# A change to a kernel

A Trainium2 kernel in raw Bass. Each change is traced through the code before it is run; then its result is given, and at the end why.

## The inputs

From the reference program:

~~~python
D_MODEL = 1024
BATCH = 1
SEQ = 512
DEPTH = 1
MEM_LEN = 256
CONV_CH = D_MODEL
CONV_K = 31
DIFF_HEADS = D_MODEL // 128
DIFF_HEAD_DIM = 64
DIFF_V_DIM = 2 * DIFF_HEAD_DIM
DIFF_WIDTH = DIFF_HEADS * DIFF_V_DIM
X_HEADS = 4
X_HEAD_DIM = D_MODEL // X_HEADS
X_WIDTH = X_HEADS * X_HEAD_DIM
N_BRANCH = 3
Q_BLOCK = 128
IN_SIZES = (
    2 * CONV_CH,
    CONV_CH,
    DIFF_WIDTH,
    DIFF_WIDTH,
    DIFF_WIDTH,
    DIFF_WIDTH,
    X_WIDTH,
    X_WIDTH,
    N_BRANCH * D_MODEL,
)
IN_COLS = sum(IN_SIZES)
IN_SPLITS = tuple(int(c) for c in np.cumsum(IN_SIZES)[:-1])
MIX_A = D_MODEL // 2
MIX_B = D_MODEL - MIX_A
CHUNK = 128
A_GROUPS = 4
A_GROUP_DIM = MIX_A // A_GROUPS
B_HEAD_DIM = 64
B_HEADS = MIX_B // B_HEAD_DIM
LORA_W = 64
LORA_A = 64
LORA_G = 160
RWKV_COLS = 3 * MIX_B + LORA_W + LORA_A + LORA_G
IN_COLS_2 = 2 * MIX_A + RWKV_COLS
FFN_HIDDEN = ((8 * D_MODEL + 3 * 256 - 1) // (3 * 256)) * 256
ALPHA = (2 * DEPTH) ** 0.25
LN_EPS = 1e-5
def setup_inputs(seed=0):
    out = dict(first_inputs(seed))
    for name, value in second_inputs(seed + 1).items():
        if name != "x":
            out[name + "_2"] = value
    return out
def setup_inputs(seed=0):
    import zlib
    import numpy as np
    out = dict(_drawn_inputs(seed))
    spreads = {}
    factors = {'mem_norm_g': 8.0,
     'conv_dw_b': 7.106,
     'conv_ln_g': 5.176,
     'conv_ln_b': 31.511,
     'diff_qn_g': 4.538,
     'diff_kn_g': 4.833,
     'lambda_q1': 3.237,
     'lambda_q2': 200.0,
     'diff_subln_g': 4.407,
     'x_qn_g': 8.0,
     'x_kn_g': 8.0,
     'emb_ln_b_2': 2.793,
     'b_ada_2': 4.839,
     'sg_ln_g_2': 29.589,
     'sg_ln_b_2': 64.0,
     'b_s_2': 7.138,
     'w_up_2': 8.0,
     'a0_2': 8.0,
     'a_up_2': 3.065,
     'k_k_2': 182.474,
     'k_a_2': 8.0,
     'r_k_2': 3.428,
     'lnx_g_2': 28.423,
     'lnx_b_2': 64.0,
     'ln1_b_2': 2.82,
     'ln2_b_2': 2.905}
    for name, (base, spread) in spreads.items():
        noise = np.random.default_rng([zlib.crc32(name.encode()), seed]).standard_normal(out[name].shape)
        drawn = base * np.exp(spread * noise) if base else spread * noise
        out[name] = __import__('jax').numpy.asarray(drawn.astype(out[name].dtype))
    for name, factor in factors.items():
        out[name] = (out[name] * factor).astype(out[name].dtype)
    return out
~~~

## The kernel

This version passes the check below. Parts that the changes do not touch are left out, as marked.

~~~python
import itertools
import math
import numpy as np
import concourse.bass as bass
from concourse import mybir
FP32 = mybir.dt.float32
FP32R = mybir.dt.float32r
ACT = mybir.ActivationFunctionType
ALU = mybir.AluOpType
AX = mybir.AxisListType.X
P = 128
D = 1024
S = 512
M = 256
KT = D // P
TT = S // P
# ... lines 17 to 20 left out
HALF = 64
# ... lines 22 to 24 left out
MIX = D // 2
FW = MIX // P
# ... lines 27 to 29 left out
CHUNK = 64
NC = S // CHUNK
UNIT = 1024
OFFSET = 64
MASKED = -1e30
LOG2_SHIFT = 20
LN_EXP = "natural_log_exp_and_others"
# ... lines 37 to 46 stand in the diff
SUM_OF = {"T2": "S2", "T3": "S3", "T1": "S1", "B22": "S4"}
AHEAD = 4
GATES_AT = 17
ROW_SPOT = {"emb": "even", "ln1": "odd", "ln2": "even", "sg": "sg"}
Y_AT_STEP = {8: (0, 1), 9: (2,), 10: (3,), 11: (4,), 12: (5,), 13: (6,)}
COLUMN_VECTORS = [
    ("norm_g", D), ("mem_norm_g", D), ("conv_dw_b", D), ("conv_ln_g", D), ("conv_ln_b", D),
    ("diff_qn_g", HALF), ("diff_kn_g", HALF), ("diff_subln_g", P), ("x_qn_g", X_DIM), ("x_kn_g", X_DIM),
    ("emb_ln_g_2", D), ("emb_ln_b_2", D), ("mu_shift_2", 1824), ("w0_2", MIX), ("a0_2", MIX),
# ... lines 56 to 76 left out
        for pair in range(KT // 2):
# ... lines 78 to 92 left out
        for half, pair in KEY_PAIRS.get(n, ()):
# ... lines 94 to 148 left out
    def up(self, *key):
        self.count += self.step
        if self.counting:
            assert key not in self.value, key
            self.value[key] = self.count
        assert self.value[key] == self.count, key
        return self.sem, self.step
    def at(self, *key):
        return self.sem, self.value.get(key, 1) if self.counting else self.value[key]
# ... lines 158 to 162 left out
    def up(self):
        self.count += 1
        return self.sem, 1
# ... lines 166 to 172 left out
    def take(self, engine, signal, *key):
        if self.free is not None:
            engine.wait_ge(*self.free[0].at(*self.free[1]))
        self.free = (signal, key)
        return self.ap
# ... lines 178 to 180 left out
    def take(self, engine, use, signal, *key):
        place = self.places[self.uses % len(self.places)]
        self.uses += 1
        assert self.of.get(use, place.ap) is place.ap, use
        self.of[use] = place.ap
        return place.take(engine, signal, *key)
# ... lines 187 to 195 left out
class Map:
    def __init__(self, nc, at, end):
        self.nc, self.at, self.end = nc, at, end
    def __call__(self, name, shape, dtype=FP32):
        size = 4 * math.prod(shape[1:])
        size = -(-size // 32) * 32
        assert self.at + size <= self.end, (name, self.at + size - self.end)
        got = self.nc.alloc_sbuf_tensor_at(name, shape, dtype, offset=self.at)
        self.at += size
        return got
    def pair(self, name, shape):
        return self(name + "_hi", shape, FP32R), self(name + "_lo", shape, FP32R)
def view(t):
    return t.bitcast(FP32)
def interleave(*tasks):
    tasks = list(tasks)
    while tasks:
        for task in list(tasks):
            if next(task, tasks) is tasks:
                tasks.remove(task)
def build(nc, dram, out):
# ... lines 217 to 231 left out
    def chain(name):
        chains.append(Chain(nc.alloc_semaphore(name)))
        return chains[-1]
# ... lines 235 to 247 left out
    here = Map(nc, parts_at + OFFSET, usable.at)
    half_weights = [here.pair(f"half_weight{n}", [P, UNIT]) for n in range(SPLIT)]
    scratch = [usable(f"scratch{n}", [P, S]) for n in range(8)]
# ... lines 251 to 258 left out
    Y_AT = usable.at
    H_AT = Y_AT + 16384 + OFFSET
    B_AT = H_AT + 32768
    M_AT = B_AT + 32768
    END = nc.sbuf_usable_end
    here = Map(nc, Y_AT, H_AT)
    y_T = here("y_T", [P, KT, S])
    assert parts_at % 512 == H_AT % 512
    here = Map(nc, H_AT, B_AT)
    h_T = here.pair("h_T", [P, KT, S])
    here = Map(nc, B_AT, M_AT)
# ... lines 270 to 272 left out
    here = Map(nc, B_AT, M_AT)
# ... lines 274 to 279 left out
    here = Map(nc, cross_at, END)
    u_pad = [here(f"conv_in{n}", [P, PAD + S]) for n in range(2)]
    here = Map(nc, cross_at, END)
# ... lines 283 to 289 left out
    here = Map(nc, mem_at, kx_at)
    junk = here("junk", [P, D])
    here = Map(nc, mem_at, kx_at)
    q_x = [here.pair(f"q_x{n}", [P, 2, S]) for n in range(2)]
    here = Map(nc, kx_at, vx_at)
    x_in = [here(f"x_in{t}", [P, D]) for t in range(TT)]
    here = Map(nc, vx_at, END)
    mem_in = [here(f"mem_in{t}", [P, D]) for t in range(MT)]
    here = Map(nc, cross_at, END)
# ... lines 299 to 307 left out
    here = Map(nc, qd_at, END)
    late_gates = [here(f"late_gate{n}", [P, S]) for n in range(4)]
    second = Map(nc, M_AT, END)
    x_rows = [second(f"x_rows{t}", [P, D]) for t in range(TT)]
    const_at = second.at
    lora_in = second("lora_in", [P, S])
    gd_T = second("gd_T", [P, 2, S])
    lora_w = second("lora_w", [P, MIX])
    g_up = second("g_up", [P, 2, MIX])
    keep = second("keep", [P, S])
    mask = second("mask", [P, 2 * CHUNK])
# ... lines 319 to 332 stand in the diff
    here = Map(nc, B_AT, M_AT)
    h2_T = here.pair("h2_T", [P, KT, S])
    here = Map(nc, Y_AT + OFFSET, H_AT)
    y_a = here.pair("y_a", [P, FW, S])
    here = Map(nc, H_AT, B_AT)
    AR = here("AR", [P, FW, 2, S])
# ... lines 339 to 355 stand in the diff
    here, there = Map(nc, Y_AT, H_AT), Map(nc, B_AT, M_AT)
    early_parts = {label: (here if n < 2 else there).pair(f"early_weight{n}", [P, UNIT]) for n, label in enumerate(EARLY)}
    here = Map(nc, H_AT, B_AT)
    h3_T = here.pair("h3_T", [P, KT, S])
    here = Map(nc, const_at, END)
# ... lines 361 to 368 left out
    here = Map(nc, B_AT, M_AT)
# ... lines 370 to 372 left out
    here = Map(nc, Y_AT + OFFSET, H_AT)
# ... lines 374 to 379 left out
    here = Map(nc, B_AT + 16384, M_AT)
    h3_full = here("h3_full", [P, KT, S])
    here = Map(nc, Y_AT, H_AT)
    full_sums = {name: here(f"full_sum_{name}", [P, KT // 2, M]) for name in ("S1", "S2", "S3")}
    full_sums["S4"] = full_sums["S1"]
    here = Map(nc, H_AT, B_AT)
    last_squares = here("last_squares", [P, D])
    there = Map(nc, sums_at, sums_end)
    hidden_hi_of = [there(f"hidden_hi{n}", [P, S], FP32R) for n in range(16)]
    hidden_hi_of += [here(f"hidden_hi{n}", [P, S], FP32R) for n in range(16, FT)]
    banks = [nc.alloc_psum_tensor(f"bank{n}", [P, 512], FP32) for n in range(8)]
    bank_places = [Place(bank[:, :]) for bank in banks]
    def bank_ring(numbers):
# ... lines 393 to 399 stand in the diff
    conv_places, silu_ring = ring([bank[:, :] for bank in banks[4:6]]), ring([bank[:, :] for bank in (banks[7], banks[5])])
    wide = bank_ring((0, 1, 2, 4, 5, 6, 7))
    seven_places = {part: bank_ring((n,)) for part, n in (("B11", 0), ("T2", 1), ("T3", 2), ("T1", 4), ("T4", 5))}
    whole_places = {"ffn_g": bank_ring((3,)), "ffn_u": bank_ring((6,))}
    gate_places = bank_ring((7,))
    half_places, last_places = bank_ring((0, 1, 2, 3)), bank_ring((3, 4, 5, 6, 7, 0, 1, 2))
    places = [Place(t[:, :]) for t in (*scratch, *more)]
    def place_ring(numbers, extra=()):
        rings.append(Ring([places[n] for n in numbers] + [Place(t[:, :]) for t in extra]))
        return rings[-1]
    conv_gate_ring, sq_ring, conv_r_ring = place_ring((0, 1)), place_ring((2, 3, 4, 6, 7)), place_ring((5,))
    norm_ring, norm_ring_q = place_ring((8, 9)), place_ring((8, 9))
    x_gate_ring, p_ring, merge_ring = place_ring((0, 1, 2, 3)), place_ring((4, 5, 6, 7)), place_ring((8, 9, 10, 0, 1))
    norm_ring_d, d_gate_ring, o_ring = place_ring((0, 1)), place_ring((2, 3)), place_ring((4,))
    last_merge_ring = place_ring((0, 1), late_gates)
# ... lines 415 to 423 stand in the diff
    for n in range(SPLIT):
        slot = half_weights[n]
        half_slots += [tuple(t[:, half * S:(half + 1) * S] for t in slot) for half in range(2)]
    half_slots.append(tuple(t[:, :] for t in last_part))
    f_logw, f_wall, f_total, s_sq = scratch[0], scratch[3], scratch[5], scratch[4:6]
    gate_tiles = {2: scratch[0:2], 5: scratch[5:7]}
    def column(name, n=0):
        at = COLUMN_AT[name] + n
# ... lines 432 to 442 left out
    class Mix:
        def __init__(self, part):
            self.part = part
        def __getitem__(self, key):
            lanes, k, tokens = key
# ... lines 448 to 505 left out
    sg_mixed, sg_out, ya_hi, ya_lo = signal("sg_mixed"), signal("sg_out"), signal("ya_hi"), signal("ya_lo")
    shift_own, shift_done, lora_ready = signal("rwkv_own_token"), signal("rwkv_shifted"), signal("lora_ready")
    pe_f, act_f, dve_f = signal("feature_pe"), signal("feature_act"), signal("feature_dve")
# ... lines 509 to 524 left out
    def mm3(pe, o, lhs, rhs, start, stop, onto=False):
        pe.matmul(o, lhs[0], rhs[0], start=start, stop=False, skip_group_check=onto)
        pe.matmul(o, lhs[0], rhs[1], start=False, stop=False, skip_group_check=onto)
        return pe.matmul(o, lhs[1], rhs[0], start=False, stop=stop, skip_group_check=onto)
    def activate(act, o, i, func, bias=0.0, scale=1.0, accum=None):
        if func in (ACT.Exp, ACT.Ln) and table[0] != LN_EXP:
            act.preload_act_table_set(LN_EXP)
            table[0] = LN_EXP
        elif func not in (ACT.Exp, ACT.Ln, ACT.Copy, ACT.Square, ACT.Identity):
            table[0] = func
        if accum is None:
            return act.activation(o, i, func, bias=bias, scale=scale)
        return act.activation(o, i, func, bias=bias, scale=scale, accum_out=accum)
# ... lines 538 to 549 left out
    def feed_hi(act, count=1):
        for _ in range(count):
# ... lines 552 to 559 left out
            elif plan[u][0] == EARLY[2]:
                act.wait_ge(*yb_lo.at(FW - 1))
# ... lines 562 to 568 left out
        return weight_lo_pool.at(u) if u in by_pool else weight_lo.at(u)
# ... lines 570 to 732 left out
    def feature_unit(pe, label, bank, rhs, width=S, mid=None, ready=None, mid_at=KT // 2):
# ... lines 734 to 744 left out
    def first_units(pe, what, labels, rhs):
# ... lines 746 to 748 left out
        def products(g, features):
            tokens = turned_columns(g)
# ... lines 751 to 819 left out
        for pair in range(KT // 2):
            pe_turn_pair(pe, what, tiles, g, pair)
    def pe_first_unit(pe, label):
        bank, (hi, lo) = unit_bank(pe, label), parts[turn_of[index[label]]]
        def products(g, k):
            tokens = turned_columns(g)
# ... lines 826 to 828 left out
        for pair in range(KT // 2):
# ... lines 830 to 866 left out
        bank = square_places.take(pe, "conv_sq", conv_r) if g == 0 else square_places["conv_sq"]
# ... lines 868 to 890 left out
        for half, pair in KEY_PAIRS.get(n, ()):
# ... lines 892 to 912 left out
        bank = side.take(pe, ("xs", h, t), expd, "x", h, t)
# ... lines 914 to 920 left out
        bank = side.take(pe, ("xt", h, t), p_lo, "x", h, t)
# ... lines 922 to 926 left out
        bank = side.take(pe, ("xo", h, c), o_gated, "x", h, c)
# ... lines 928 to 1000 left out
        bank = side.take(pe, ("dt", h, t), p_lo, "d", h, t)
# ... lines 1002 to 1006 left out
        bank = side.take(pe, ("do", h), o_normed, h)
# ... lines 1008 to 1015 left out
        bank = stats.take(pe, ("do", h), o_r, h)
# ... lines 1017 to 1019 left out
        bank = stats.take(pe, (what, h), norm_r, what, h)
# ... lines 1021 to 1093 left out
    def pe_second_in(pe):
# ... lines 1095 to 1097 left out
        out_banks = []
        for pair in range(KT // 2):
            token_unit(pe, ("pv", 0), pair, out_banks, h2_T, lambda t: side.take(pe, ("pv", t), sg_gelu, t))
        head = head_features(lambda f: pe_features(pe, f), lambda f: pe_tokens(pe, f))
        for i, n in enumerate(SHIFT_ORDER):
# ... lines 1103 to 1109 stand in the diff
                for g in range(4):
# ... lines 1111 to 1123 stand in the diff
        bank = feature_banks(f).take(pe, ("a", f), act_f, f, "a")
        pe.matmul(bank, lora_w[HALF:P, cols], lora_in[HALF:P, :], start=True, stop=True).then_inc(*pe_f.up(f, "a"))
        yield
        bank = stats.take(pe, ("kk", f), dve_f, f, "clamped")
        pe.wait_ge(*act_f.at(f, "sq"))
        pe.matmul(bank, ones_head[:, :], f_sq[f][:, :], start=True, stop=True).then_inc(*pe_f.up(f, "kk"))
# ... lines 1130 to 1132 left out
        yield
        yield
        yield
    def pe_tokens(pe, f):
        bank = stats.take(pe, ("bonus", f), dve_f, f, "bonus")
# ... lines 1138 to 1144 stand in the diff
                pe.wait_ge(*shift_done.at(8 + f))
            for i in range(TT):
                done = pe.transpose(bank[:, cut(i)], source[:, cut(i)], ident[:, :])
            done.then_inc(*pe_f.up(f, "tok", n))
            if n % 2:
                yield
    def pe_square(pe, bank, lhs, rhs, m, rows, lanes):
        return pe.matmul(bank[lanes, cut(m, CHUNK)], lhs(m, rows), rhs(m, rows), start=True, stop=True)
    def pe_squares(pe, bank, lhs, rhs, crossed=False, turned=False):
# ... lines 1154 to 1157 left out
    def pe_level(pe, banks, Y, V, table, crossed):
        for m in range(8):
            for part in range(2):
                rows = cut(part ^ crossed, CHUNK)
# ... lines 1162 to 1175 left out
    def pe_chunks(pe, f):
        LM0, LM1, X, Y, V, AL = work[f % 2]
        K_tok, V_tok = tokens[f % 2]
        table, masked, rows_of, identity = chunk_parts(f)
        pe.wait_ge(*dve_f.at(f, "K"))
        def matrices(source):
            pair = [wide.take(pe, ("LM", f, source, j), dve_c, f, "masked", source, j) for j in range(2)]
            for n in range(TT):
# ... lines 1184 to 1190 stand in the diff
        matrices(0)
        yield
        for level in range(6):
            bank = wide.take(pe, ("V", f, level), dve_c, f, "V", level)
            if level == 0:
# ... lines 1196 to 1219 left out
            pe.wait_ge(*act_f.at(f, "tok", 3))
# ... lines 1221 to 1226 left out
        pair = [wide.take(pe, ("GH", f, half), (act_c, dve_c)[half], f, "GH", half) for half in range(2)]
# ... lines 1228 to 1238 left out
        pair = [wide.take(pe, ("QP", f, part), dve_c, f, "Q", part) for part in range(2)]
        pe.wait_ge(*act_c.at(f, "GH", 0))
        pe.wait_ge(*dve_c.at(f, "GH", 1))
        for n in range(TT):
            for j in range(2):
                for part in range(2):
                    m, lanes, heads = TT * j + n, cut(part, CHUNK), head_rows(j)
# ... lines 1246 to 1249 left out
        pair = [wide.take(pe, ("ZY", f, part), act_c, f, "y0", part) for part in range(2)]
        for first, second in (("BH", "KV"), ("HR", "VR")):
            for n in range(TT):
                for name in (first, second):
                    for j in range(2):
                        for part in range(2):
                            m, lanes, heads = TT * j + n, cut(part, CHUNK), head_rows(j)
# ... lines 1257 to 1270 left out
    def pe_states(pe, f):
        P_T, Z = chunk_state[f % 2]
        Q_f, y0 = AR[:, f, 1, :], k_T[:, f, :]
        for c in range(1, NC - 1):
# ... lines 1275 to 1280 left out
            for j in range(2):
                heads = head_rows(j)
# ... lines 1283 to 1285 left out
        bank = state_banks(f).take(pe, ("later", f), dve_s, f, "later")
        pe.wait_ge(*dve_s.at(f, "state", NC - 2))
        pe.wait_ge(*dve_c.at(f, "Q", 1))
        for c in range(1, NC):
            for j in range(2):
                heads = head_rows(j)
# ... lines 1292 to 1294 left out
        bank = state_banks(f).take(pe, ("mean", f), dve_s, f, "centred")
        pe.wait_ge(*dve_s.at(f, "later"))
        pe.matmul(bank, ones_head[:, :], y0, start=True, stop=True).then_inc(*pe_s.up(f, "mean"))
        yield
        bank = state_banks(f).take(pe, ("var", f), act_s, f, "r")
        pe.wait_ge(*act_s.at(f, "sq"))
# ... lines 1301 to 1306 stand in the diff
        yield
    def shift_target(n):
        if n < 12:
# ... lines 1310 to 1321 stand in the diff
    def pe_rwkv(pe):
        pe.wait_ge(*masks_ready.at())
        pe.wait_ge(*ident_ready.at(1))
        rwkv_rounds(lambda f: pe_features(pe, f), lambda f: pe_tokens(pe, f), lambda f: pe_chunks(pe, f),
                    lambda f: pe_states(pe, f), lambda: pe_out_steps(pe), lambda v: pe_gate_rows(pe, v))
# ... lines 1327 to 1334 left out
    def pe_out_steps(pe):
        pe.wait_ge(*ya_lo.at(TT - 1))
        for pair in range(KT // 2 - 1):
# ... lines 1338 to 1341 left out
    def pe_second_out(pe):
        pe.wait_ge(*yb_lo.at(FW - 1))
# ... lines 1344 to 1361 left out
    def pe_sevens(pe, n):
        blocks = {"B11": (0, firsts), "T4": (KT // 2, lasts), "B21": (KT // 2, firsts)}
        def moving(part, k):
            if part in SUM_OF:
                return tuple(t[:, k, :] for t in sums[SUM_OF[part]])
            at, tokens = blocks[part]
            return tuple(t[:, at + k, tokens] for t in h3_T)
        def product_of(part, bank, start=True):
# ... lines 1370 to 1426 left out
    def act_root(act, o, i, log, scale, bias, got):
        activate(act, log, i, ACT.Ln, bias=bias, scale=scale).then_inc(*act_own.up())
        act.wait_ge(*act_own.last())
        activate(act, o, log, ACT.Exp, scale=-0.5).then_inc(*got)
    def act_square_rows(act, what, t, source, loaded):
        act.wait_ge(*loaded.at())
        activate(act, junk[:, :], source[:, :], ACT.Square, accum=spot(what, "sq", t)).then_inc(*act_own.up())
# ... lines 1434 to 1437 left out
    def act_turned(act, what, hi, gain, g, k):
        act.wait_ge(*turned.at(what, g, turned_last(what, k)))
        activate(act, hi[:, k, turned_columns(g)], turned_bank(what, g, k), ACT.Copy, scale=column(gain, k)).then_inc(
            *turned_hi.up(what, g, k))
    def act_take(act, label, o, func):
        act.wait_ge(*product.at(*label))
        activate(act, o, units[label], func).then_inc(*taken["act"].up(*label))
    def act_norm_root(act, what, h, bank, o, size, width=S):
        act.wait_ge(*norm_sum.at(what, h))
        act_root(act, o[:, 0:width], bank[:, 0:width], o[:, 0:width], 1.0 / size, EPS6, norm_r.up(what, h))
    def act_branch_hi(act, name, n, source, step):
        act.wait_ge(*step)
        act.activation(branch[0][:, n, :], source, ACT.Copy).then_inc(*branch_hi.up(name, n))
    def act_program(act):
# ... lines 1452 to 1463 left out
        for n in range(KT - 1):
# ... lines 1465 to 1481 left out
            if n == 0:
# ... lines 1483 to 1485 left out
                activate(act, silu_row[:, :], silu_row[:, :], ACT.Silu).then_inc(*silu_row_ready.up())
# ... lines 1487 to 1499 left out
    def act_key_squares(act, half):
        for t in range(MT):
            o = norm_ring.take(act, ("xk", half, t), key_turned, 2 * half + 1)
            act.wait_ge(*product.at("xk", half, "tile", t))
            for m in range(2):
                activate(act, o[:, cut(m, X_DIM)], key_places["xk", half, t][:, cut(m, X_DIM)], ACT.Square,
                         accum=spot("xk", half, "sq", n=4)[:, 2 * t + m:2 * t + m + 1]).then_inc(*act_own.up())
# ... lines 1507 to 1659 left out
    def act_differential(act):
# ... lines 1661 to 1667 left out
        def turns(h, t):
# ... lines 1669 to 1671 left out
            act.activation(a_T[0][:, 0:t + 1, cut(t)], grid(side["dt", h, t][:, 0:(t + 1) * P]), ACT.Copy).then_inc(
# ... lines 1673 to 1682 left out
        def o_square(h):
            o = o_ring.take(act, h, o_gated, "d", h)
            act.wait_ge(*value.at("d", h))
            act.activation(o, side["do", h], ACT.Square).then_inc(*o_sq.up(h))
# ... lines 1687 to 1694 left out
        activate(act, lam[:, 2:4], lam[:, 0:2], ACT.Exp).then_inc(*lam_exp.up())
        for h in range(HEADS):
# ... lines 1697 to 1731 left out
            if h in DV_AT:
                half = DV_AT[h]
                feed_hi(act, KT // 2)
                for t in range(TT):
# ... lines 1736 to 1738 left out
                    act.activation(v_d[0][:, t, :], side["dv", half, t], ACT.Copy).then_inc(*v_hi.up("d", half, t))
# ... lines 1740 to 1788 left out
    def act_modulated(act, what, hi, n, g, features):
# ... lines 1790 to 1792 left out
        for k in features:
            gain, shift = fold[:, 2 * n, k:k + 1], fold[:, 2 * n + 1, k:k + 1]
            if k % 2 and what == "ln1":
                activate(act, hi[:, k, turned_columns(g)], turned_bank(what, g, k), ACT.Identity, bias=shift, scale=gain).then_inc(
# ... lines 1797 to 1802 left out
            activate(act, modulated_full(what, g, k), turned_bank(what, g, k), ACT.Identity, bias=shift, scale=gain).then_inc(
# ... lines 1804 to 1825 left out
    def act_second_in(act):
# ... lines 1827 to 1835 left out
        for t in range(TT):
            v = sg_ring.take(act, t, sg_lo, t)
            act.wait_ge(*product.at("pv", 0, "tile", t))
            activate(act, v, side["pv", t], ACT.Gelu_apprx_tanh).then_inc(*sg_gelu.up(t))
        head = head_features(lambda f: act_features(act, f), lambda f: act_tokens(act, f))
        for i, n in enumerate(SHIFT_ORDER):
            feed_hi(act)
# ... lines 1843 to 1848 stand in the diff
                    act.wait_ge(*sg_mixed.at(i - 1))
                act.wait_ge(*sg_out.at(i, "shifted"))
                act.activation(v_sg[0][:, :], sg_ring[i], ACT.Copy).then_inc(*sg_hi.up(i))
            if 4 <= i < 4 + TT:
                t = i - 4
                act.wait_ge(*sg_out.at(t, "gated"))
# ... lines 1855 to 1862 stand in the diff
        act.wait_ge(*pe_f.at(f, "w"))
        if f:
            act.wait_ge(*dve_f.at(f - 1, "A"))
        activate(act, f_logw[:, :], feature_banks(f)["w", f], ACT.Sigmoid, bias=column("w0_2", f)).then_inc(*act_f.up(f, "log_w"))
        act.wait_ge(*pe_f.at(f, "a"))
        activate(act, f_a[f][:, :], feature_banks(f)["a", f], ACT.Sigmoid, bias=column("a0_2", f)).then_inc(*act_f.up(f, "a"))
        act.wait_ge(*shift_done.at(4 + f))
        if f == 2:
            act.wait_ge(*pe_f.at(0, "bonus"))
        act.activation(f_sq[f][:, :], k_T[:, f, :], ACT.Square, scale=column("k_k_2", f)).then_inc(*act_f.up(f, "sq"))
        yield
        act.wait_ge(*dve_f.at(f, "before"))
        activate(act, f_logw[:, :], f_logw[:, :], ACT.Exp).then_inc(*act_f.up(f, "w_before"))
        yield
        act.wait_ge(*dve_f.at(f, "clamped"))
        activate(act, f_sq[f][:, :], f_sq[f][:, :], ACT.Ln, scale=2.0 ** LOG2_SHIFT).then_inc(*act_own.up())
        act.wait_ge(*act_own.last())
        activate(act, f_sq[f][:, :], f_sq[f][:, :], ACT.Exp, bias=SHIFT, scale=-0.5).then_inc(*act_f.up(f, "kk_r"))
        yield
        if f:
            act.wait_ge(*dve_f.at(f - 1, "ke"))
        activate(act, f_wall[:, :], f_total[:, :], ACT.Exp).then_inc(*act_f.up(f, "w_all"))
        yield
        act.wait_ge(*dve_f.at(f, "last_w"))
        activate(act, f_wall[:, :], f_total[:, :], ACT.Exp, scale=-1.0).then_inc(*act_f.up(f, "inverse"))
        yield
        act.wait_ge(*dve_f.at(f, "to_end"))
        activate(act, f_wall[:, :], f_wall[:, :], ACT.Exp).then_inc(*act_f.up(f, "end"))
        yield
        yield
    def act_tokens(act, f):
        LM0, AL = work[f % 2][0], work[f % 2][5]
        by_head = "p (n j c) -> p n j c"
        for n in range(4):
# ... lines 1897 to 1903 stand in the diff
                o, bank = LM0[:, :, :, 2 * CHUNK:3 * CHUNK].rearrange("p j n c -> p n j c"), bank.rearrange(by_head, j=2, c=CHUNK)
            else:
                o, bank = tokens[f % 2][n - 2][:, :, :], grid(bank)
            act.activation(o, bank, ACT.Copy).then_inc(*act_f.up(f, "tok", n))
            if n % 2:
                yield
    def act_chunks(act, f):
# ... lines 1911 to 1915 left out
        for level in range(1, 6):
            yield
            if level < 5:
                act.wait_ge(*pe_c.at(f, "X", level))
                act.activation(X, grid(wide["X", f, level], CHUNK), ACT.Copy).then_inc(*act_c.up(f, "X", level))
            else:
                act.wait_ge(*pe_c.at(f, "LkV"))
                act.activation(X, grid(wide["LkV", f], CHUNK), ACT.Copy).then_inc(*act_c.up(f, "LkV"))
            act.wait_ge(*pe_c.at(f, "Y", level))
            act.activation(Y[:, :, :], grid(wide["Y", f, level], CHUNK), ACT.Copy).then_inc(*act_c.up(f, "Y", level))
            yield
        act.wait_ge(*pe_c.at(f, "GH", 0))
        act.activation(AL[:, 0:TT, :, :], wide["GH", f, 0].rearrange("p (m two c) -> p m two c", two=2, c=CHUNK), ACT.Copy).then_inc(
# ... lines 1929 to 1931 left out
        for part in range(2):
# ... lines 1933 to 1935 left out
            act.activation(by_part(Z, part), grid(wide["ZY", f, part][:, 0:4 * CHUNK], CHUNK), ACT.Copy).then_inc(
# ... lines 1937 to 1941 left out
    def act_states(act, f):
# ... lines 1943 to 1948 left out
        act.activation(s_sq[f % 2][:, :], k_T[:, f, :], ACT.Square).then_inc(*act_s.up(f, "sq"))
# ... lines 1950 to 1954 left out
        act.activation(y_b[:, f, 0, :], k_T[:, f, :], ACT.Copy).then_inc(*yb_hi.up(f))
# ... lines 1956 to 1998 left out
    def act_whole(act, n):
# ... lines 2000 to 2004 left out
        activate(act, gate, whole_places["ffn_g"][n], ACT.Silu).then_inc(*gate_taken.up(n))
# ... lines 2006 to 2008 left out
    def act_sevens(act, n):
# ... lines 2010 to 2018 left out
        activate(act, gate[:, lasts], gate_half, ACT.Silu).then_inc(*seven_act.up(n, "C21"))
        act_parts(act, n + 1, 4, 5)
        act.wait_ge(*used.at(n, "B21"))
        activate(act, gate[:, firsts], seven_places["B11"][n][:, 0:M], ACT.Silu).then_inc(*seven_act.up(n, "C11"))
# ... lines 2023 to 2037 left out
    def act_ffn(act):
# ... lines 2039 to 2056 left out
        for t in range(TT):
            mean, square = last_spots(t)
            act.wait_ge(*last_mean.at(t))
            activate(act, last_squares[:, :], x_rows[t][:, :], ACT.Square, bias=mean, accum=square).then_inc(*act_own.up())
            act.wait_ge(*act_own.last())
            act_root(act, spot(ROW_SPOT["ln2"], t, "r"), square, spot(ROW_SPOT["ln2"], t, "ln"), 1.0 / D, EPS5, row_root.up("ln2", t))
    def mult(dve, o, a, b):
        return dve.tensor_tensor(o, a, b, ALU.mult)
# ... lines 2065 to 2073 left out
    def dve_square_rows(dve, what, t, source, loaded):
        dve.wait_ge(*loaded.at())
        dve.scalar_tensor_tensor(out=dve_junk, in0=source[:, :], scalar=1.0, in1=source[:, :], op0=ALU.mult, op1=ALU.mult,
                                 accum_out=spot(what, "sq", t)).then_inc(*row_squared.up(t))
    def dve_root_rows(dve, what, t, source):
        dve.wait_ge(*rooted.at(what, t))
        dve.tensor_scalar(source[:, :], source[:, :], spot(what, "r", t), None, ALU.mult).then_inc(*row_ready.up(what, t))
    def dve_branch_lo(dve, name, n, source):
        dve_rest(dve, branch[1][:, n, :], source, branch[0][:, n, :], branch_hi.at(name, n)).then_inc(*branch_lo.up(name, n))
    def dve_piece_stat(dve, what, t, source, pieces, n):
        found = spot(ROW_SPOT[what], t, "stats", n=6 * pieces)
        dve.bn_stats(found[:, 6 * n:6 * n + 6], source[:, cut(n, 512)]).then_inc(*dve_own.up())
    def dve_row_stat(dve, what, t, source, pieces, done=0):
# ... lines 2087 to 2299 left out
    def dve_differential(dve):
# ... lines 2301 to 2315 left out
        def mix(h, t):
            n = (t + 1) * P
            s0, s1 = s_ring["s", h, t, 0][:, 0:n], s_ring["s", h, t, 1][:, 0:n]
            inverse, second = spot("d", h % 2, t, "inverse", n=2), spot("d", h % 2, t, "second")
# ... lines 2320 to 2325 left out
            fused(dve, s0, s1, second, s0, ALU.mult, ALU.add).then_inc(*mixed.up("d", h, t))
# ... lines 2327 to 2335 left out
        def out_gated(h):
            dve.wait_ge(*o_r.at(h))
            fused(dve, o_ring[h], side["do", h], o_gain, o_ring[h], ALU.mult, ALU.mult).then_inc(*o_normed.up(h))
# ... lines 2339 to 2347 left out
        dve.tensor_scalar(q_gain, column("diff_qn_g"), HALF ** -0.5, None, ALU.mult).then_inc(*dve_own.up())
# ... lines 2349 to 2354 left out
        for h in range(HEADS):
# ... lines 2356 to 2387 left out
            if h in DV_AT:
                half = DV_AT[h]
                feed_lo(dve, KT // 2)
                for t in range(TT):
                    dve_rest(dve, v_d[1][:, t, :], side["dv", half, t], v_d[0][:, t, :], v_hi.at("d", half, t)).then_inc(
# ... lines 2393 to 2430 left out
    def dve_fold(dve):
# ... lines 2432 to 2436 left out
        dve.tensor_scalar(one_minus_ka[:, :], vector_columns("k_a_2", FW), -1.0, 1.0, ALU.mult, ALU.add).then_inc(*dve_own.up())
# ... lines 2438 to 2496 left out
    def dve_second_in(dve):
        dve_rest(dve, w_sp[1][:, :], w_s[:, :], w_sp[0][:, :], wsp_hi.at()).then_inc(*wsp_lo.up())
        dve.wait_ge(*rows_loaded.at("emb", 1, 1))
        for n in range(4):
            if n >= 2:
                feed_lo(dve)
            for half in range(2):
                dve_gain_rows(dve, "emb", n, half, rows).then_inc(*moved.up("emb", n, half))
        feed_lo(dve, KT // 2)
        head = head_features(lambda f: dve_features(dve, f), lambda f: dve_tokens(dve, f))
        for i, n in enumerate(SHIFT_ORDER):
            feed_lo(dve)
# ... lines 2509 to 2523 stand in the diff
            head_steps(head, i)
    def dve_spatial(dve, t):
        v = sg_ring[t]
        dve.wait_ge(*sg_gelu.at(t))
        dve_row_stat(dve, "sg", t, v, 1)
        dve_row_norm(dve, "sg", t, v, dve_own.up())
        if t == 0:
            dve.wait_ge(*rows_loaded.at("sg", 2))
        dve.wait_ge(*dve_own.last())
        mult(dve, v, v, rows[0][:, :]).then_inc(*dve_own.up())
        dve.wait_ge(*dve_own.last())
        dve.tensor_tensor(v, v, rows[1][:, :], ALU.add).then_inc(*sg_out.up(t, "shifted"))
        dve_rest(dve, v_sg[1][:, :], v, v_sg[0][:, :], sg_hi.at(t)).then_inc(*sg_lo.up(t))
    def dve_features(dve, f):
# ... lines 2538 to 2541 left out
        dve.wait_ge(*shift_done.at(4 + f))
        dve.wait_ge(*act_f.at(f, "log_w"))
        dve.tensor_scalar(f_logw[:, :], f_logw[:, :], -math.exp(-0.5), None, ALU.mult).then_inc(*dve_own.up())
        dve.wait_ge(*dve_own.last())
        dve.tensor_tensor_scan(f_total[:, :], keep[:, :], f_logw[:, :], 0.0, ALU.mult, ALU.add).then_inc(*dve_f.up(f, "total"))
        dve.wait_ge(*dve_f.at(f, "total"))
        dve.tensor_tensor(f_logw[:, :], f_total[:, :], f_logw[:, :], ALU.subtract).then_inc(*dve_f.up(f, "before"))
        yield
        dve.wait_ge(*pe_f.at(f, "kk"))
        dve.tensor_scalar(f_sq[f][:, :], stats["kk", f], 1e-24, None, ALU.max).then_inc(*dve_f.up(f, "clamped"))
        yield
# ... lines 2553 to 2560 stand in the diff
        mult(dve, f_kk[f][:, :], f_kk[f][:, :], f_a[f][:, :]).then_inc(*dve_f.up(f, "b"))
        yield
        dve.tensor_scalar(f_a[f][:, :], f_a[f][:, :], column("k_a_2", f), one_minus_ka[:, f:f + 1], ALU.mult, ALU.add).then_inc(
            *dve_own.up())
        dve.wait_ge(*dve_own.last())
        mult(dve, f_a[f][:, :], f_a[f][:, :], K_f).then_inc(*dve_f.up(f, "k"))
        dve.wait_ge(*dve_f.at(f, "k"))
        fused(dve, f_sq[f][:, :], R_f, column("r_k_2", f), f_a[f][:, :], ALU.mult, ALU.mult).then_inc(*dve_f.up(f, "rk"))
        yield
        dve.wait_ge(*act_f.at(f, "w_all"))
        mult(dve, R_f, R_f, f_wall[:, :]).then_inc(*dve_f.up(f, "R"))
        dve.tensor_copy(grid(last_w, 1), grid(f_wall[:, :], CHUNK)[:, :, CHUNK - 1:CHUNK]).then_inc(*dve_f.up(f, "last_w"))
        by_chunk = grid(f_total[:, :], CHUNK)
# ... lines 2574 to 2582 stand in the diff
                          ALU.subtract).then_inc(*dve_f.up(f, "to_end"))
        yield
        dve.wait_ge(*act_f.at(f, "end"))
        mult(dve, f_kk[f][:, :], f_kk[f][:, :], f_wall[:, :]).then_inc(*dve_f.up(f, "be"))
        mult(dve, f_a[f][:, :], f_a[f][:, :], f_wall[:, :]).then_inc(*dve_f.up(f, "ke"))
        yield
    def dve_tokens(dve, f):
        V_f = v_T[:, f, :]
        yield
        dve.wait_ge(*pe_f.at(f, "tok", 3))
        mult(dve, V_f, stats["bonus", f], V_f).then_inc(*dve_f.up(f, "bonus"))
        yield
    def dve_chunks(dve, f):
# ... lines 2596 to 2598 left out
        def masks(source):
            for j in range(2):
                dve.wait_ge(*pe_c.at(f, "LM", source, j))
                if source == 0 and j == 0 and f > 1:
                    dve.wait_ge(*pe_c.at(f - 2, "ZY", 1))
                mult(dve, (LM0, LM1)[source][:, j, :, 0:2 * CHUNK], grid(wide["LM", f, source, j]), spread(mask[:, :], TT)).then_inc(
# ... lines 2605 to 2610 left out
        for level in range(6):
            dve.wait_ge(*pe_c.at(f, "V", level))
            mult(dve, (V if level else X)[:, :, :], grid(wide["V", f, level], CHUNK), spread(levels[:, level, :], 8)).then_inc(
# ... lines 2614 to 2619 left out
            if level == 4:
                if f > 1:
                    dve.wait_ge(*pe_s.at(f - 2, "later"))
                else:
                    dve.wait_ge(*pe_f.at(1, "tok", 3))
                dve.wait_ge(*dve_f.at(f, "last_w"))
# ... lines 2626 to 2629 left out
        dve.tensor_copy(AL[:, TT:2 * TT, :, :], wide["GH", f, 1].rearrange("p (m two c) -> p m two c", two=2, c=CHUNK)).then_inc(
# ... lines 2631 to 2633 left out
        for part in range(2):
            dve.wait_ge(*pe_c.at(f, "QP", part))
            o = by_part(P_T, part)
            dve.tensor_tensor(o, grid(wide["QP", f, part])[:, :, CHUNK:2 * CHUNK], o, ALU.add).then_inc(*dve_c.up(f, "P", part))
        for part in range(2):
            o = by_part(grid(AR[:, f, 1, :], CHUNK), part)
            dve.tensor_tensor(o, grid(wide["QP", f, part])[:, :, 0:CHUNK], o, ALU.add).then_inc(*dve_c.up(f, "Q", part))
        yield
        yield
    def dve_states(dve, f):
        P_T, Z = chunk_state[f % 2]
        y0 = k_T[:, f, :]
        for c in range(1, NC - 1):
            dve.wait_ge(*pe_s.at(f, "state", c))
            dve.tensor_tensor(Z[:, c, :], Z[:, c, :], state_banks(f)["state", f, c][:, 0:HALF], ALU.add).then_inc(*dve_s.up(f, "state", c))
# ... lines 2649 to 2655 left out
        fused(dve, y0, state_banks(f)["mean", f], -1.0 / HALF, y0, ALU.mult, ALU.add).then_inc(*dve_s.up(f, "centred"))
# ... lines 2657 to 2762 left out
        up = up_tiles[n % 2]
# ... lines 2764 to 2902 left out
        at = COLUMN_AT[name]
        packed.reshape(-1)[at * P:at * P + v.size] = v
    return np.ascontiguousarray(packed.T)
def kernel(**inputs):
# ... lines 2907 to 2914 left out
    for name in ("lambda_q1", "lambda_k1", "lambda_q2", "lambda_k2"):
        plain(name, name, (1, HALF))
    for name, size in (("emb_ln_g", D), ("emb_ln_b", D), ("ln1_g", D), ("ln1_b", D), ("ln2_g", D), ("ln2_b", D),
                       ("sg_ln_g", MIX), ("sg_ln_b", MIX), ("b_s", MIX)):
        plain(name, name + "_2", (1, size))
    plain("w_up", "w_up_2", (64, MIX))
# ... lines 2921 to 2927 stand in the diff
    out = nc.dram_tensor("out", (S, D), FP32, kind="ExternalOutput").ap()
    build(nc, dram, out)
    result = run_bass_kernel_spmd(nc, [{"in_" + n: a for n, a in arrays.items()}], core_ids=[0])
    return result.results[0]["out"].reshape(1, S, D)
~~~

## The check

Each version is built for the chip and then run in the instruction-level simulator with its race detector on. The run must end, and the outputs must be finite and agree with the reference within bounds. A version can fail by a data race, a semaphore race, a deadlock, NaN or inf, wrong values, a read of memory that it has not written, or a refusal by the build. The simulator fills memory that was never written with NaN and refuses most reads of bytes that still belong to an earlier tile. The race detector takes semaphore waits and drains, with what follows from them, as order. Queue order serves between TensorE's matmuls and transposes, except in the row-tile case below; on another engine it does not order a compute instruction's write after an earlier compute instruction's read, whatever the distance. It also counts as data races, when nothing orders them, two engines on one PSUM bank and 32-partition quadrant, reads included; two matmuls from different row tiles of one tiling mode into one bank and quadrant; and two Pool instructions in which different Q7 cores both read or both write the same 16 partitions, the cores being counted from each operand's start partition. A wait on an engine's compute instruction covers its earlier compute instructions. Most reads of SBUF or PSUM bytes last written under another tensor's name are refused, padding included.

## Change 1, to the kernel above

~~~diff
--- before.py
+++ after.py
@@ -37,10 +37,9 @@
 RAW, SPLIT = 4, 3
 LEAD = {1: 5, 2: 6}
 DV_AT = {0: 0, 5: 1}
-SHIFT_ORDER = (12, 13, 14, 0, 4, 1, 5, 8, 9, 2, 6, 10, 3, 7, 11)
+SHIFT_ORDER = (12, 4, 0, 13, 14, 8, 5, 1, 9, 6, 2, 10, 7, 3, 11)
 OUT_FEEDS = (4, 8, 12)
-HEAD_STEPS = {6: 1, 7: 3, 8: 2, 9: 2, 10: 2, 11: 2, 12: 2, 13: 2, 14: 2}
-PE_HEAD_STEPS = HEAD_STEPS | {10: 0, 11: 4}
+HEAD_STEPS = {4: 1, 5: 2, 6: 2, 7: 3, 8: 2, 9: 2, 10: 2, 11: 3, 12: 2, 13: 3, 14: 3}
 SEVENS = tuple(n for n in range(2, FT) if n % 3)
 STEPS = ("B11", "T2", "T3", "T1", "T4", "B21", "B22")
 HALVES = ("g0", "g1", "u0", "u1")
@@ -319,14 +318,16 @@
     levels = second("levels", [P, 6, CHUNK])
     ident_2 = second("ident_2", [P, CHUNK], FP32R)
     Bw_at = second.at
-    Bw = [second(f"Bw{n}", [P, S]) for n in range(2)]
+    Bw = [second(f"Bw{n}", [P, S]) for n in range(3)]
     loose_at = second.at
     here = Map(nc, loose_at, END)
-    u_T = here("u_T", [P, FW, S])
-    v_sg = here.pair("v_sg", [P, MIX])
+    here.at = END // 64 * 64 - 34 * 1024
     w_s = here("w_s", [P, 4 * P])
     w_sp = here.pair("w_sp", [P, 4 * P])
+    v_sg = here.pair("v_sg", [P, MIX])
     rows = [here(f"rows{n}", [P, S]) for n in range(4)]
+    v_tiles = [here(f"v_tile{n}", [P, S]) for n in range(TT)]
+    u_T = here("u_T", [P, FW, S])
     here = Map(nc, Bw_at, loose_at)
     wide_mask = here("wide_mask", [P, 2, P])
     wide_levels = here("wide_levels", [P, 6, P])
@@ -339,17 +340,15 @@
     k_T = here("k_T", [P, FW, S])
     v_T = here("v_T", [P, FW, S])
     here, there = Map(nc, B_AT, M_AT), Map(nc, loose_at, END)
+    f_sq, f_a, f_kk = ([scratch[n], None, scratch[n], None] for n in (2, 1, 6))
+    f_sq[1], f_a[1], f_kk[1] = (there(f"f_{c}1", [P, S]) for c in ("sq", "a", "kk"))
     work, tokens = [], []
     for n in range(2):
         LM0, LM1 = there(f"LM{n}a", [P, 2, TT, 3 * CHUNK]), here(f"LM{n}k", [P, 2, TT, 2 * CHUNK])
         V, Y, AL = here(f"V{n}", [P, 8, CHUNK]), here(f"Y{n}", [P, 8, CHUNK]), there(f"AL{n}", [P, 8, 2, CHUNK])
         work.append((LM0, LM1, AL[:, :, 1, :], Y, V, AL))
         tokens.append([(here if n else there)(f"tok{n}{c}", [P, TT, P]) for c in "kv"])
-    state_at = there.at
     chunk_state = [(here(f"P_T{n}", [P, NC, CHUNK]), here(f"Z{n}", [P, NC, CHUNK])) for n in range(2)]
-    there = Map(nc, state_at, END)
-    f_sq, f_a, f_kk = ([scratch[n], None, scratch[n], None] for n in (2, 1, 6))
-    f_sq[1], f_a[1], f_kk[1] = (there(f"f_{c}1", [P, S]) for c in ("sq", "a", "kk"))
     f_sq[3], f_a[3], f_kk[3] = scratch[7], here("f_a3", [P, S]), here("f_kk3", [P, S])
     here = Map(nc, H_AT, B_AT)
     y_b = here("y_b", [P, FW, 2, S], FP32R)
@@ -393,7 +392,7 @@
         rings.append(Ring([bank_places[n] for n in numbers]))
         return rings[-1]
     units, stats, side = bank_ring((0, 1, 2)), bank_ring((3,)), bank_ring((4, 5, 6, 7))
-    feature_places = bank_ring((4, 5, 6, 7))
+    mixed_places, feature_places = bank_ring((4, 5)), bank_ring((6, 7))
     row_places = bank_ring((4, 5, 6, 7, 3, 1, 2))
     mem_places, key_places = bank_ring((6, 7)), bank_ring((6, 7))
     value_places, square_places = bank_ring((0, 4, 1, 6)), bank_ring((5,))
@@ -415,9 +414,9 @@
     act_ring, modulated_ring = place_ring((0, 1)), place_ring((2, 3, 4))
     up_tiles, gate_half, third_sum = scratch[2:4], scratch[4][:, 0:M], scratch[4][:, M:S]
     first_copy, second_sum = scratch[7][:, 0:M], scratch[7][:, M:S]
-    sg_ring = place_ring((0, 1, 2, 3))
+    sg_ring = place_ring((), v_tiles)
     s_ring = place_ring((), (*scratch[5:8], *more))
-    s_out_ring, product_ring = place_ring((), (scratch[7], scratch[6])), place_ring((), scratch[5:8])
+    s_out_ring, product_ring = place_ring((), (scratch[7], scratch[4])), place_ring((), scratch[5:8])
     final_ring = place_ring((), (scratch[7], *scratch[0:4]))
     firsts, lasts = slice(0, M), slice(M, S)
     half_slots = []
@@ -1103,7 +1102,7 @@
             feature_unit(pe, ("rwkv", n), units.take(pe, ("rwkv", n), shift_done, n), h2_T)
             if 2 <= i < 2 + TT:
                 t = i - 2
-                bank = side.take(pe, ("sg", t), sg_out, t)
+                bank = mixed_places.take(pe, ("sg", t), sg_out, t)
                 if t == 0:
                     pe.wait_ge(*wsp_lo.at())
                 pe.wait_ge(*sg_lo.at(t))
@@ -1111,13 +1110,17 @@
                     done = mm3(pe, bank[:, cut(g)], (v_sg[0][:, cut(g)], v_sg[1][:, cut(g)]),
                                (w_sp[0][:, cut(g)], w_sp[1][:, cut(g)]), True, True)
                 done.then_inc(*sg_mixed.up(t))
-            head_steps(head, i, PE_HEAD_STEPS)
+            head_steps(head, i)
     def feature_banks(f):
+        return feature_places if f < 3 else wide
+    def token_banks(f):
         return feature_places if f < 2 else wide
+    def weighted(f):
+        return Bw[2 if f == 2 else f % 2]
     def pe_features(pe, f):
         cols = cut(f)
         if f == 0:
-            pe.wait_ge(*lora_ready.at("gd"))
+            pe.wait_ge(*lora_ready.at("tanh"))
             pe.wait_ge(*lora_loaded.at(3))
         bank = feature_banks(f).take(pe, ("w", f), act_f, f, "log_w")
         pe.matmul(bank, lora_w[0:HALF, cols], lora_in[0:HALF, :], start=True, stop=True).then_inc(*pe_f.up(f, "w"))
@@ -1138,7 +1141,7 @@
         pe.wait_ge(*dve_f.at(f, "rk"))
         pe.matmul(bank, ones_head[:, :], f_sq[f][:, :], start=True, stop=True).then_inc(*pe_f.up(f, "bonus"))
         for n, (source, step) in enumerate(((AR[:, f, 0, :], "A"), (f_kk[f][:, :], "be"), (f_a[f][:, :], "ke"), (v_T[:, f, :], None))):
-            bank = feature_banks(f).take(pe, ("tok", f, n), act_f, f, "tok", n)
+            bank = token_banks(f).take(pe, ("tok", f, n), act_f, f, "tok", n)
             if step:
                 pe.wait_ge(*dve_f.at(f, step))
             else:
@@ -1184,7 +1187,7 @@
                 for part in range(2):
                     for j in range(2):
                         heads, tok = head_rows(j), slice(n * P + part * CHUNK, n * P + (part + 1) * CHUNK)
-                        lhs = Bw[f % 2][heads, tok] if source == 0 else k_T[heads, f, tok]
+                        lhs = weighted(f)[heads, tok] if source == 0 else k_T[heads, f, tok]
                         done = pe.matmul(pair[j][cut(part, CHUNK), cut(n)], lhs, AR[heads, f, :, tok], start=True, stop=True)
                         if n == TT - 1 and part == 1:
                             done.then_inc(*pe_c.up(f, "LM", source, j))
@@ -1301,6 +1304,8 @@
         pe.matmul(bank, ones_head[:, :], s_sq[f % 2][:, :], start=True, stop=True).then_inc(*pe_s.up(f, "var"))
         yield
         bank = state_banks(f).take(pe, ("gate", f), dve_s, f, "y")
+        if f == 0:
+            pe.wait_ge(*lora_ready.at("gd"))
         for n in range(2):
             done = pe.matmul(bank, g_up[:, n, cut(f)], gd_T[:, n, :], start=n == 0, stop=n == 1)
         done.then_inc(*pe_s.up(f, "gate"))
@@ -1310,12 +1315,12 @@
             return (AR[:, n % 4, 1, :], k_T[:, n % 4, :], v_T[:, n % 4, :])[n // 4]
         return lora_in[:, :] if n == 12 else gd_T[:, n - 13, :]
     def head_features(features, tokens):
-        return itertools.chain(features(0), features(1), tokens(0), tokens(1))
+        return itertools.chain(features(0), features(1), tokens(0), features(2), tokens(1))
     def head_steps(head, i, steps=HEAD_STEPS):
         for _ in range(steps.get(i, 0)):
             next(head, None)
     def rwkv_rounds(features, tokens, chunks, states, out_steps, gate_rows):
-        interleave(chunks(0), chunks(1), itertools.chain(features(2), features(3)))
+        interleave(chunks(0), chunks(1), features(3))
         interleave(itertools.chain(tokens(2), tokens(3)), chunks(2), chunks(3), states(0), states(1))
         interleave(states(2), states(3), out_steps())
         gate_rows(2)
@@ -1843,6 +1848,9 @@
             act.wait_ge(*product.at("rwkv", n))
             activate(act, shift_target(n), units["rwkv", n], ACT.Copy, scale=spot("one_minus_mu", n=15)[:, n:n + 1]).then_inc(
                 *shift_own.up(n))
+            if i == 1:
+                act.wait_ge(*shift_done.at(12))
+                activate(act, lora_in[0:HALF, :], lora_in[0:HALF, :], ACT.Tanh).then_inc(*lora_ready.up("tanh"))
             if i < TT:
                 act_row_root(act, "sg", i, EPS5)
                 if i:
@@ -1855,8 +1863,8 @@
                 act.activation(y_a[0][:, :, cut(t)], grid(s_out_ring[t]), ACT.Copy).then_inc(*ya_hi.up(t))
             if i == 4:
                 act_identity(act)
+            if i == 7:
                 act.wait_ge(*shift_done.at(14))
-                activate(act, lora_in[0:HALF, :], lora_in[0:HALF, :], ACT.Tanh).then_inc(*lora_ready.up("tanh"))
                 activate(act, gd_T[:, :, :], gd_T[:, :, :], ACT.Sigmoid).then_inc(*lora_ready.up("gd"))
             head_steps(head, i)
     def act_features(act, f):
@@ -1897,7 +1905,7 @@
             act.wait_ge(*pe_f.at(f, "tok", n))
             if n == 0 and f > 1:
                 act.wait_ge(*pe_c.at(f - 2, "ZY", 1))
-            bank = feature_banks(f)["tok", f, n]
+            bank = token_banks(f)["tok", f, n]
             if n == 0:
                 o, bank = AL[:, :, 0, :].rearrange("p (j n) c -> p n j c", n=TT), bank.rearrange(by_head, j=2, c=CHUNK)
             elif n == 1:
@@ -2509,15 +2517,15 @@
             o, p = shift_target(n), units["rwkv", n]
             dve.wait_ge(*shift_own.at(n))
             fused(dve, o[:, 1:S], p[:, 0:S - 1], column("mu_shift_2", n), o[:, 1:S], ALU.mult, ALU.add).then_inc(*shift_done.up(n))
-            if i < TT:
-                dve_spatial(dve, i)
             if 3 <= i < 3 + TT:
                 t = i - 3
                 s = s_out_ring.take(dve, t, ya_lo, t)
                 dve.wait_ge(*sg_mixed.at(t))
-                dve.tensor_tensor(s, side["sg", t], rows[2][:, :], ALU.add).then_inc(*sg_out.up(t))
+                dve.tensor_tensor(s, mixed_places["sg", t], rows[2][:, :], ALU.add).then_inc(*sg_out.up(t))
                 dve.wait_ge(*sg_out.at(t))
                 mult(dve, grid(s), grid(s), u_T[:, :, cut(t)]).then_inc(*sg_out.up(t, "gated"))
+            if i < TT:
+                dve_spatial(dve, i)
             if 4 <= i < 4 + TT:
                 t = i - 4
                 dve_rest(dve, y_a[1][:, :, cut(t)], grid(s_out_ring[t]), y_a[0][:, :, cut(t)], ya_hi.at(t)).then_inc(*ya_lo.up(t))
@@ -2553,8 +2561,6 @@
         dve.wait_ge(*act_f.at(f, "kk_r"))
         if f == 2:
             dve.wait_ge(*pe_f.at(0, "tok", 1))
-        if f == 0:
-            dve.wait_ge(*ya_lo.at(TT - 1))
         fused(dve, f_kk[f][:, :], K_f, column("k_k_2", f), f_sq[f][:, :], ALU.mult, ALU.mult).then_inc(*dve_f.up(f, "kk"))
         dve.wait_ge(*dve_f.at(f, "kk"))
         fused(dve, A_f, f_kk[f][:, :], -1.0, f_logw[:, :], ALU.mult, ALU.mult).then_inc(*dve_f.up(f, "A"))
@@ -2574,9 +2580,9 @@
         dve.tensor_copy(grid(end_sum, 1), by_chunk[:, :, CHUNK - 1:CHUNK]).then_inc(*dve_own.up())
         yield
         dve.wait_ge(*act_f.at(f, "inverse"))
-        if f > 1:
+        if f == 3:
             dve.wait_ge(*pe_c.at(f - 2, "LM", 1, 1))
-        mult(dve, Bw[f % 2][:, :], f_kk[f][:, :], f_wall[:, :]).then_inc(*dve_f.up(f, "Bw"))
+        mult(dve, weighted(f)[:, :], f_kk[f][:, :], f_wall[:, :]).then_inc(*dve_f.up(f, "Bw"))
         mult(dve, K_f, f_a[f][:, :], f_wall[:, :]).then_inc(*dve_f.up(f, "K"))
         dve.wait_ge(*dve_f.at(f, "K"))
         dve.tensor_tensor(grid(f_wall[:, :], CHUNK), grid(end_sum, 1).broadcast_to([P, NC, CHUNK]), by_chunk,
@@ -2921,7 +2927,7 @@
     plain("a_up", "a_up_2", (64, MIX))
     plain("g_up", "g_up_2", (160, MIX))
     arrays["w_s"] = np.ascontiguousarray(np.asarray(inputs["w_s_2"])[0].transpose(2, 0, 1))
-    nc = bacc.Bacc("TRN2", target_bir_lowering=False, num_devices=1)
+    nc = bacc.Bacc("TRN2", target_bir_lowering=False, num_devices=1, dynamic_dma_scratch_size=8192)
     dram = {}
     for name, a in arrays.items():
         dram[name] = nc.dram_tensor("in_" + name, a.shape, FP32, kind="ExternalInput").ap()
~~~

### Trace

1. The diff, hunk by hunk.
- `SHIFT_ORDER` reordered; `HEAD_STEPS` starts at i=4, 24 steps; `PE_HEAD_STEPS` removed.
- `Bw` grows to 3; w_s, w_sp, v_sg, rows, new `v_tiles`, u_T placed from END-34 KiB.
- `f_sq[1], f_a[1], f_kk[1]` move to the start of `loose_at`; LM0, AL and tokens[0] follow.
- PSUM: `mixed_places` banks 4, 5; `feature_places` banks 6, 7.
- `sg_ring` on `v_tiles`; `s_out_ring` on scratch[7], scratch[4].
- PE: sg bank from `mixed_places`; `feature_banks` f<3, `token_banks` f<2, `weighted`; features(0) waits "tanh"; "gd" wait moved to `pe_states`.
- features(2) moves into the head, between tokens(0) and tokens(1).
- ACT: Tanh at i==1, Sigmoid of gd_T at i==7.
- DVE: `dve_spatial` after the sg add; `ya_lo` wait at f==0 removed; "LM" wait only for f==3.
- DMA scratch set to 8192.

2. Space. w_s 2 + w_sp 4 + v_sg 4 + rows 8 + v_tiles 8 + u_T 8 = 34 KiB = 34816 bytes, ending at END//64*64 <= END. From `loose_at`: f1 6 KiB, then LM0a 6, AL0 4, tok0 4, LM1a 6, AL1 4: 30 KiB, as before; Bw adds 2 KiB, the smaller scratch frees 8. END is not printed, so the overlaps below use an estimate: before, loose_at + 30 KiB <= END; now loose_at moves 2 KiB up relative to a window 8 KiB wider, so room L >= 36 KiB. The tail block starts at offset L-34 KiB >= 2 KiB. With L near 36 to 40: f_sq[1], f_a[1], f_kk[1] (0 to 6 KiB) may cover w_s and w_sp; LM0a (6 to 12) covers w_sp or v_sg; AL0 covers v_sg or rows.

3. Head schedule. Yields per features on ACT: 7; on DVE: "before", "clamped", "b", "rk", end_sum, to_end, ke: 7; PE: after "a", around "kk" and three more, the middle left out, taken as 7. Tokens: 2 on each. Head total 7+7+2+7+2 = 25 yields against 24 steps: 1+2+2+3+2+2+2+3+2+3+3 = 25 on recount, so it matches. Cumulative: i=4:1, 5:3, 6:5, 7:8, 8:10, 9:12, 10:14, 11:17, 12:19, 13:22, 14:25. features(0) is steps 1-7, features(1) 8-14, tokens(0) 15-16, features(2) 17-23, tokens(1) 24-25.

4. Are shifts done before use? Order: i0=12, i1=4, i2=0, i3=13, i4=14, i5=8, i6=5, i7=1, i8=9, i9=6, i10=2, i11=10. features(0) at i=4 needs 12, 4, 0; features(1) at i=7 needs 5 (i6) and 1 (i7, same trip, earlier in DVE order); features(2) at i=11 needs 6, 2; tokens(0) needs 8, tokens(1) 9. ACT i==7 waits `shift_done.at(14)` from i4. None waits on a later trip.

5. Banks 6, 7 against `side`. The pv tiles took banks 4 to 7 through shared `bank_places`; each `take` waits the earlier holder's signal (`sg_gelu`, then `act_f`). `mixed_places` t=2 waits `sg_out` of t=0, made by DVE at i=3; PE takes at i=4. Closed by `Place.take`.

6. Removed `ya_lo.at(TT - 1)` wait. It guarded scratch[6], then in `s_out_ring`. That ring now uses scratch[7] and [4], and f_kk[0] = scratch[6] has no other user in this phase. scratch[7] = f_sq[3] is written after the head; scratch[4] = s_sq[0] in states. f_logw, f_a[0], f_sq[0], f_wall (scratch 0 to 3) are freed from `sg_ring`, now on `v_tiles`.

7. features(1) at step 8 (i=7) writes f_a[1], f_sq[1] on ACT. The last readers of w_sp: PE sg matmuls at i=5 (t=3). ACT at i=7 waits `sg_out.at(3, "gated")`, which follows DVE's wait on `sg_mixed.at(3)`. w_s was read by `dve_rest` into w_sp earlier still. That order holds whatever the overlap. LM0 and AL0 first written at step 15 (i=11), after `ya_hi` 3 on ACT, whose wait covers DVE's reads of rows[2], u_T and v tiles.

8. features(2) now before tokens(1), sharing scratch with f=0. ACT step 17 writes `f_logw` after `dve_f.at(1, "A")`. It writes `f_a[2]` = scratch[1], last read by PE's transpose ("tok", 0, 2) and DVE "ke" of f=0. ACT at step 16 waited `pe_f.at(0, "tok", 2)` and `"tok", 3`, and that transpose waited `dve_f.at(0, "ke")`: ordered. `f_sq[2]` waits `pe_f.at(0, "bonus")`; `f_kk[2]` waits `pe_f.at(0, "tok", 1)`. f_total: DVE writes "total" for f=2 after `act_f.at(2, "log_w")`, which covers ACT's earlier reads. f_wall: ACT waits `dve_f.at(1, "ke")`.

9. Bank 3 (`stats`). Takes on PE: kk0, kk1, bonus0 (step 15), kk2 (step 18), bonus1 (step 24). kk2 waits `dve_f` (0, "bonus"), made on DVE at step 16. bonus1 waits (2, "clamped"), step 18. No cycle. DVE's bonus writes V_f after `pe_f.at(f, "tok", 3)`.

10. Banks 6, 7 ring: w0, a0, w1, a1, tok0 n=0..3, w2, a2, tok1. w2 waits ACT ("tok", 0, 2), step 16; tok(1,0) waits "log_w" of f=2, step 17. The Trainium skill (PSUM) forbids two row tiles in one bank at the same time: w uses rows 0:64, a rows 64:128, in alternating banks, each retake behind an ACT wait.

11. `last_w` and `end_sum`: are they per f? `dve.tensor_copy(grid(last_w, 1), ...)` writes them in features(f); `dve_chunks` at level 4 waits `dve_f.at(f, "last_w")` and reads in left-out lines. Their definitions (2538 to 2541, 2596 to 2598) are left out. features(0) and features(1) both ran before chunks(0), so at least two copies exist. If indexed f % 2, features(2) would overwrite f=0's copy before chunks(0) level 4, giving wrong values. In the earlier order features(2) reached last_w at round 5 while level 4 of chunks(0) lies near round 10 or later, and features(3) at round 12; f=2 thus already wrote ahead of f=0's read, which needs a separate copy. The suspicion closes on that count.

12. Bw. f=2 writes Bw[2] at step 22, no earlier Bw reader, so the dropped wait guarded only Bw[0]. f=3 writes Bw[1] after `pe_c.at(1, "LM", 1, 1)`. `wide_mask`, `wide_levels` alias Bw_at: 1+3 = 4 KiB, Bw[0] and Bw[1]. Bw[0] for f=0 is written at step 6 (i=7), earlier than before; the readers of the wide tables are left out, and on the printed lines `masks_ready` is only awaited by PE in `pe_rwkv`. This remains open on the printed lines.

13. features(3) in rounds 1 to 7 beside chunks(0), chunks(1) on `wide`. f_a3, f_kk3 lie in B_AT over h2_T, last read by PE at i=14; ACT writes f_a3 after `pe_f.at(3, "a")`, a later matmul, and matmuls complete in order (Trainium skill, TensorE). ACT writes f_sq[3] after `ya_lo`? DVE's `ya_lo` 2 read scratch[7] at i=6; ACT's later waits on `dve_f` cover it. DVE step 6 for f=3 waits LM source 1 of f=1, produced in PE's chunks(1) by an earlier round or independent of it; the lines are partly left out.

14. tokens[1] lies in B_AT over h2_T; written at step 25 (i=14) after `pe_f.at(1, "tok", n)`, issued after the unit i=14. tokens[0] is in `there`. The gate matmul waits "gd" at f==0; `g_up` loading is covered by `lora_loaded.at(3)`.

15. Weighing. No certain fault appears. Possible ones: the earlier Bw[0] write over the wide mask tables, and the loads into the moved tail block over bytes of the first layer, both on left-out lines. The riskiest printed access is ACT's write of f_a[1] over w_s, closed by `act.wait_ge(*sg_out.at(t, "gated"))` at i=7. The forecast is a pass.

Verdict before the run: it passes the check (chance of passing: 66 in 100).

### Result

The version passed the check. It also gave the right result on a Trainium2 chip.

## Why change 1 passed

A near version deadlocked:

~~~text
DeadlockException: Deadlock detected!
simulate(): machine quiescent with 6 timeline(s) still parked — deadlock:
  Core 0: ACT waits for PE, PE waits for ACT.
  Core 0: ACT is stuck at I-2510 (EventSemaphore, just before kernel.py:1856): sg_mixed (Sem198) is 2 and must be >= 3. PE I-12780 (Matmult, kernel.py:527) would add 1, but comes 40 instructions after I-12737, where PE is stuck; 1 more instruction would add to it.
  Core 0: PE is stuck at I-12737 (EventSemaphore, just before kernel.py:1126): lora_ready (Sem204) is 0 and must be >= 1. ACT I-2515 (Activation, kernel.py:535) would add 1, but comes 5 instructions after I-2510, where ACT is stuck; 1 more instruction would add to it.
[cut]
~~~

From that version to this one:

~~~diff
--- before.py
+++ after.py
@@ -40,5 +40,5 @@
 SHIFT_ORDER = (12, 4, 0, 13, 14, 8, 5, 1, 9, 6, 2, 10, 7, 3, 11)
 OUT_FEEDS = (4, 8, 12)
-HEAD_STEPS = {3: 1, 4: 2, 5: 2, 6: 3, 7: 2, 8: 2, 9: 2, 10: 3, 11: 2, 12: 2, 13: 2, 14: 2}
+HEAD_STEPS = {4: 1, 5: 2, 6: 2, 7: 3, 8: 2, 9: 2, 10: 2, 11: 3, 12: 2, 13: 3, 14: 3}
 SEVENS = tuple(n for n in range(2, FT) if n % 3)
 STEPS = ("B11", "T2", "T3", "T1", "T4", "B21", "B22")
@@ -1849,4 +1849,7 @@
             activate(act, shift_target(n), units["rwkv", n], ACT.Copy, scale=spot("one_minus_mu", n=15)[:, n:n + 1]).then_inc(
                 *shift_own.up(n))
+            if i == 1:
+                act.wait_ge(*shift_done.at(12))
+                activate(act, lora_in[0:HALF, :], lora_in[0:HALF, :], ACT.Tanh).then_inc(*lora_ready.up("tanh"))
             if i < TT:
                 act_row_root(act, "sg", i, EPS5)
@@ -1859,9 +1862,7 @@
                 act.wait_ge(*sg_out.at(t, "gated"))
                 act.activation(y_a[0][:, :, cut(t)], grid(s_out_ring[t]), ACT.Copy).then_inc(*ya_hi.up(t))
-            if i == 3:
+            if i == 4:
                 act_identity(act)
-                act.wait_ge(*shift_done.at(12))
-                activate(act, lora_in[0:HALF, :], lora_in[0:HALF, :], ACT.Tanh).then_inc(*lora_ready.up("tanh"))
-            if i == 6:
+            if i == 7:
                 act.wait_ge(*shift_done.at(14))
                 activate(act, gd_T[:, :, :], gd_T[:, :, :], ACT.Sigmoid).then_inc(*lora_ready.up("gd"))
~~~

The weak point is PE's changed wait in `pe_features`, `pe.wait_ge(*lora_ready.at("tanh"))`, set against ACT's `act.wait_ge(*sg_mixed.at(i - 1))`. Both waits block their engine's instruction stream, so the increment each one needs must come from a point the other engine can still reach. The rule comes from the code and the deadlock message.

In the near version `HEAD_STEPS` began at `3: 1`. PE therefore entered features(0) at the end of trip i=3, having issued the sg products for t=0 and t=1 only. That matches "sg_mixed (Sem198) is 2 and must be >= 3". ACT at i=3 waited for `sg_mixed.at(2)`, which PE makes at i=4. The Tanh, under `if i == 3:`, came after that wait (I-2515 behind I-2510). PE parked on `lora_ready` at 0 and ACT parked on `sg_mixed`.

In this version the Tanh is issued under `if i == 1:`, ahead of ACT's first `sg_mixed` wait. It needs `shift_done.at(12)`, made on trip i=0 since `SHIFT_ORDER` starts with 12. The head also starts at `4: 1`, so PE issues the t=2 product at i=4 before it reaches the `lora_ready` wait. Either edit alone likely breaks this cycle (not run).

The trace in hindsight. No step traced the deciding pair: PE's `lora_ready.at("tanh")` wait against ACT's `sg_mixed.at(i - 1)`. Step 4 checked only `shift_done`. Step 1 says "24 steps"; the sum is 25, as step 3 recounts. Step 6 says scratch[6] has no other user in this phase; `f_kk[2]` is also scratch[6] and is now written in the head, behind the `pe_f.at(0, "tok", 1)` wait that step 8 names. Step 12 says Bw[0] for f=0 is written at "step 6 (i=7), earlier than before". The old `HEAD_STEPS` reach 1, 4, 6 at i=6, 7, 8, and the old DVE step held it at i=8, so that claim stands. Steps 2, 7, 11, 12 and 13 rested on an estimated END or on left-out lines. The pass settles the doubts on the wide mask tables, the moved tail block and `last_w`.

To carry over. When interleaved work is pulled to an earlier loop trip in raw Bass, take each blocking wait on one engine and find the trip at which the other engine issues its increment. Check that this increment does not sit behind a wait on something the first engine issues only later.
